# Prompt attention on the full 128-row array: key residuals stacked on both partition halves, value and compressed products over a whole group pair, and the SBUF overlays and loads that follow

A Trainium2 kernel in raw Bass, reviewed for correctness before it was run.

## The reference

~~~python
import jax
import jax.numpy as jnp
from jax import lax
import numpy as np
D_MODEL = 1024
BATCH = 1
SEQ = 512
DEPTH = 2
DEC_BATCH = 8
DEC_SEQ = 4
PAST_LEN = 256
PAGE_SIZE = 128
N_MIXERS = 2
CONV_EXPAND = 2
D_CONV = CONV_EXPAND * D_MODEL
CONV_WIDTH = 31
CONV_STATE = CONV_WIDTH - 1
N_HEADS = 16
HEAD_DIM = D_MODEL // N_HEADS
N_KV_GROUPS = 4
HEADS_PER_GROUP = N_HEADS // N_KV_GROUPS
D_ATTN = N_HEADS * HEAD_DIM
D_KV = N_KV_GROUPS * HEAD_DIM
CMP_BLOCK = 32
CMP_STRIDE = 16
CMP_HIDDEN = 2 * HEAD_DIM
SEL_BLOCK = 64
N_SELECT = 16
WINDOW = 512
N_BRANCH = 3
N_KV_SLOTS = 6
N_PAGED_SLOTS = 4
Q_BLOCK = 64
NSA_IN = 2 * D_ATTN + N_KV_SLOTS * D_KV + N_BRANCH * N_HEADS
N_CONV_LAYERS = (DEPTH + 1) // 2
N_NSA_LAYERS = DEPTH // 2
NORM_EPS = 1e-6
FORCE_SCORE = 1e4
kernel_name = "conformer_conv_nsa_hybrid_step"
def rms_norm(x, g):
    xf = x.astype(jnp.float32)
    y = xf * lax.rsqrt(jnp.mean(xf * xf, axis=-1, keepdims=True) + NORM_EPS)
    return (y * g.astype(jnp.float32)).astype(x.dtype)
def layer_norm(x, g, b):
    xf = x.astype(jnp.float32)
    xc = xf - jnp.mean(xf, axis=-1, keepdims=True)
    var = jnp.mean(xc * xc, axis=-1, keepdims=True)
    y = xc * lax.rsqrt(var + NORM_EPS) * g.astype(jnp.float32) + b.astype(jnp.float32)
    return y.astype(x.dtype)
def alibi_slopes():
    h = jnp.arange(1, N_HEADS + 1, dtype=jnp.float32)
    return jnp.exp2(-8.0 * h / N_HEADS).reshape(1, 1, N_KV_GROUPS, HEADS_PER_GROUP, 1)
def masked_softmax(s, mask):
    s = jnp.where(mask, s, -jnp.inf)
    m = jnp.max(s, axis=-1, keepdims=True)
    m = jnp.where(jnp.isfinite(m), m, 0.0)
    e = jnp.where(mask, jnp.exp(s - m), 0.0)
    return e / jnp.maximum(jnp.sum(e, axis=-1, keepdims=True), 1e-30)
def conv_mixer(h, buf, w_in, dw_w, dw_b, ln_g, ln_b, w_out):
    a, gl, z = jnp.split(h @ w_in, 3, axis=-1)
    v = a * jax.nn.sigmoid(gl)
    vp = jnp.concatenate([buf.astype(v.dtype), v], axis=1)
    c = lax.conv_general_dilated(vp, dw_w[:, None, :].astype(vp.dtype), window_strides=(1,), padding="VALID",
                                 dimension_numbers=("NWC", "WIO", "NWC"), feature_group_count=D_CONV) + dw_b
    c = jax.nn.silu(layer_norm(c, ln_g, ln_b))
    y = (c * jax.nn.silu(z)) @ w_out
    return y, vp[:, -CONV_STATE:]
def nsa_project(h, w_in):
    b, t = h.shape[:2]
    u = h @ w_in
    q, z, kv, gl = jnp.split(u, [D_ATTN, 2 * D_ATTN, 2 * D_ATTN + N_KV_SLOTS * D_KV], axis=-1)
    return (q.reshape(b, t, N_HEADS, HEAD_DIM), z,
            kv.reshape(b, t, N_KV_SLOTS, N_KV_GROUPS, HEAD_DIM),
            gl.reshape(b, t, N_HEADS, N_BRANCH))
def compress(k, pe, w1, w2):
    n_cmp = (k.shape[1] - CMP_BLOCK) // CMP_STRIDE + 1
    idx = jnp.arange(n_cmp)[:, None] * CMP_STRIDE + jnp.arange(CMP_BLOCK)[None, :]
    kb = k[:, idx] + pe[:, None, :]
    hid = jax.nn.silu(jnp.einsum("bclgd,ldh->bcgh", kb, w1))
    c_end = jnp.arange(n_cmp) * CMP_STRIDE + (CMP_BLOCK - 1)
    return jnp.einsum("bcgh,hd->bcgd", hid, w2), c_end
def to_blocks(k):
    b, t = k.shape[:2]
    return k.reshape(b, t // SEL_BLOCK, SEL_BLOCK, N_KV_GROUPS, HEAD_DIM).transpose(0, 3, 1, 2, 4)
def nsa_core(q, gate_logit, q_pos, kc, vc, c_end, ks_blk, vs_blk, kw, vw, w_pos):
    b, nq = q.shape[:2]
    n_sb = ks_blk.shape[2]
    scale = HEAD_DIM ** -0.5
    slopes = alibi_slopes()
    qg = q.reshape(b, nq, N_KV_GROUPS, HEADS_PER_GROUP, HEAD_DIM)
    dist_c = q_pos[:, None] - c_end[None, :]
    s_c = (jnp.einsum("bqghd,bcgd->bqghc", qg, kc).astype(jnp.float32) * scale
           - slopes * dist_c[None, :, None, None, :].astype(jnp.float32))
    p_c = masked_softmax(s_c, (dist_c >= 0)[None, :, None, None, :])
    o_c = jnp.einsum("bqghc,bcgd->bqghd", p_c.astype(vc.dtype), vc)
    blk = jnp.arange(n_sb)
    c_start = c_end - (CMP_BLOCK - 1)
    overlap = ((c_start[:, None] < (blk[None, :] + 1) * SEL_BLOCK)
               & (c_end[:, None] >= blk[None, :] * SEL_BLOCK)).astype(jnp.float32)
    imp = jnp.einsum("bqghc,cj->bqgj", p_c, overlap)
    cur = (q_pos // SEL_BLOCK)[:, None]
    forced = (blk[None, :] == 0) | (blk[None, :] == cur) | (blk[None, :] == cur - 1)
    eligible = blk[None, :] <= cur
    score = jnp.where(forced[None, :, None, :], FORCE_SCORE, imp)
    score = jnp.where(eligible[None, :, None, :], score, -jnp.inf)
    top_s, top_i = lax.top_k(score, min(N_SELECT, n_sb))
    bi = jnp.arange(b)[:, None, None, None]
    gi = jnp.arange(N_KV_GROUPS)[None, None, :, None]
    k_sel = ks_blk[bi, gi, top_i]
    v_sel = vs_blk[bi, gi, top_i]
    n_keys = top_i.shape[-1] * SEL_BLOCK
    key_pos = top_i[..., None] * SEL_BLOCK + jnp.arange(SEL_BLOCK)
    dist_s = q_pos[None, :, None, None, None] - key_pos
    s_s = (jnp.einsum("bqghd,bqgnld->bqghnl", qg, k_sel).astype(jnp.float32) * scale
           - slopes[..., None] * dist_s[:, :, :, None].astype(jnp.float32))
    mask_s = (jnp.isfinite(top_s)[..., None] & (dist_s >= 0)).reshape(b, nq, N_KV_GROUPS, 1, n_keys)
    p_s = masked_softmax(s_s.reshape(b, nq, N_KV_GROUPS, HEADS_PER_GROUP, n_keys), mask_s)
    o_s = jnp.einsum("bqghm,bqgmd->bqghd", p_s.astype(v_sel.dtype),
                     v_sel.reshape(b, nq, N_KV_GROUPS, n_keys, HEAD_DIM))
    dist_w = q_pos[:, None] - w_pos[None, :]
    s_w = (jnp.einsum("bqghd,bwgd->bqghw", qg, kw).astype(jnp.float32) * scale
           - slopes * dist_w[None, :, None, None, :].astype(jnp.float32))
    mask_w = ((dist_w >= 0) & (dist_w <= WINDOW) & (w_pos[None, :] >= 0))[None, :, None, None, :]
    p_w = masked_softmax(s_w, mask_w)
    o_w = jnp.einsum("bqghw,bwgd->bqghd", p_w.astype(vw.dtype), vw)
    g = jax.nn.sigmoid(gate_logit.astype(jnp.float32)).reshape(b, nq, N_KV_GROUPS, HEADS_PER_GROUP, N_BRANCH, 1)
    o = g[..., 0, :] * o_c + g[..., 1, :] * o_s + g[..., 2, :] * o_w
    return o.reshape(b, nq, D_ATTN).astype(q.dtype)
def nsa_prompt(h, w_in, w_out, pe, w1, w2):
    bsz, t = h.shape[:2]
    q, z, kv, gl = nsa_project(h, w_in)
    kc, c_end = compress(kv[:, :, 0], pe[0], w1[0], w2[0])
    vc, _ = compress(kv[:, :, 1], pe[1], w1[1], w2[1])
    ks_blk = to_blocks(kv[:, :, 2])
    vs_blk = to_blocks(kv[:, :, 3])
    kvw = jnp.concatenate([jnp.zeros((bsz, WINDOW, 2, N_KV_GROUPS, HEAD_DIM), kv.dtype), kv[:, :, 4:6]], axis=1)
    n_qb = t // Q_BLOCK
    qb = q.reshape(bsz, n_qb, Q_BLOCK, N_HEADS, HEAD_DIM).swapaxes(0, 1)
    glb = gl.reshape(bsz, n_qb, Q_BLOCK, N_HEADS, N_BRANCH).swapaxes(0, 1)
    def block(args):
        i, q_i, g_i = args
        qs = i * Q_BLOCK
        q_pos = qs + jnp.arange(Q_BLOCK)
        w = lax.dynamic_slice_in_dim(kvw, qs, WINDOW + Q_BLOCK, axis=1)
        w_pos = qs - WINDOW + jnp.arange(WINDOW + Q_BLOCK)
        return nsa_core(q_i, g_i, q_pos, kc, vc, c_end, ks_blk, vs_blk, w[:, :, 0], w[:, :, 1], w_pos)
    o = lax.map(block, (jnp.arange(n_qb), qb, glb)).swapaxes(0, 1).reshape(bsz, t, D_ATTN)
    y = (o * jax.nn.silu(z)) @ w_out
    return y, kv[:, :, :N_PAGED_SLOTS], kv[:, t - min(WINDOW, t):, 4:6]
def nsa_sample(h, cache_kv, li, page_table, win_buf, w_in, w_out, pe, w1, w2):
    s = h.shape[1]
    past = page_table.shape[1] * PAGE_SIZE
    q, z, kv, gl = nsa_project(h, w_in)
    q_pos = past + jnp.arange(s)
    total = past + s
    n_sb = -(-total // SEL_BLOCK)
    sel_pad = n_sb * SEL_BLOCK - total
    win_keep = win_buf.shape[1]
    w_pos = past - win_keep + jnp.arange(win_keep + s)
    def one_seq(args):
        pages, kv_i, q_i, g_i, wb_i = args
        past_kv = cache_kv[li, pages].reshape(past, N_PAGED_SLOTS, N_KV_GROUPS, HEAD_DIM)
        full = jnp.concatenate([past_kv.astype(kv_i.dtype), kv_i[:, :N_PAGED_SLOTS]], axis=0)[None]
        kc, c_end = compress(full[:, :, 0], pe[0], w1[0], w2[0])
        vc, _ = compress(full[:, :, 1], pe[1], w1[1], w2[1])
        sel = jnp.pad(full[:, :, 2:4], ((0, 0), (0, sel_pad), (0, 0), (0, 0), (0, 0)))
        w = jnp.concatenate([wb_i.astype(kv_i.dtype), kv_i[:, 4:6]], axis=0)[None]
        o = nsa_core(q_i[None], g_i[None], q_pos, kc, vc, c_end, to_blocks(sel[:, :, 0]), to_blocks(sel[:, :, 1]),
                     w[:, :, 0], w[:, :, 1], w_pos)
        return o[0]
    o = lax.map(one_seq, (page_table, kv, q, gl, win_buf))
    y = (o * jax.nn.silu(z)) @ w_out
    new_win = jnp.concatenate([win_buf.astype(kv.dtype), kv[:, :, 4:6]], axis=1)[:, -win_keep:]
    return y, kv[:, :, :N_PAGED_SLOTS], new_win
def setup_inputs(seed: int = 0) -> dict:
    key = jax.random.key(seed)
    ks = jax.random.split(key, 24)
    nrm = lambda k, shape, sc: jax.random.normal(k, shape, jnp.float32) * sc
    n_pages = PAST_LEN // PAGE_SIZE
    n_used = DEC_BATCH * n_pages
    n_pool = (5 * n_used + 3) // 4
    perm = jax.random.permutation(ks[0], n_pool)
    page_table = perm[:n_used].reshape(DEC_BATCH, n_pages).astype(jnp.int32)
    win_keep = min(WINDOW, PAST_LEN)
    return {
        "x_prompt": nrm(ks[1], (BATCH, SEQ, D_MODEL), 1.0),
        "x_sample": nrm(ks[2], (DEC_BATCH, DEC_SEQ, D_MODEL), 1.0),
        "cache_kv": nrm(ks[3], (N_NSA_LAYERS, n_pool, PAGE_SIZE, N_PAGED_SLOTS, N_KV_GROUPS, HEAD_DIM), 1.0),
        "state_kv_win": nrm(ks[4], (N_NSA_LAYERS, DEC_BATCH, win_keep, 2, N_KV_GROUPS, HEAD_DIM), 1.0),
        "state_conv": nrm(ks[5], (N_CONV_LAYERS, DEC_BATCH, CONV_STATE, D_CONV), 0.5),
        "page_table": page_table,
        "norm_g": 1.0 + nrm(ks[6], (DEPTH, D_MODEL), 0.02),
        "final_norm_g": 1.0 + nrm(ks[7], (D_MODEL,), 0.02),
        "conv_w_in": nrm(ks[8], (N_CONV_LAYERS, D_MODEL, 3 * D_CONV), D_MODEL ** -0.5),
        "conv_dw_w": nrm(ks[9], (N_CONV_LAYERS, CONV_WIDTH, D_CONV), CONV_WIDTH ** -0.5),
        "conv_dw_b": nrm(ks[10], (N_CONV_LAYERS, D_CONV), 0.02),
        "conv_ln_g": 1.0 + nrm(ks[11], (N_CONV_LAYERS, D_CONV), 0.02),
        "conv_ln_b": nrm(ks[12], (N_CONV_LAYERS, D_CONV), 0.02),
        "conv_w_out": nrm(ks[13], (N_CONV_LAYERS, D_CONV, D_MODEL), D_CONV ** -0.5),
        "nsa_w_in": nrm(ks[14], (N_NSA_LAYERS, D_MODEL, NSA_IN), D_MODEL ** -0.5),
        "nsa_w_out": nrm(ks[15], (N_NSA_LAYERS, D_ATTN, D_MODEL), D_ATTN ** -0.5),
        "nsa_cmp_pe": nrm(ks[16], (N_NSA_LAYERS, 2, CMP_BLOCK, HEAD_DIM), 0.1),
        "nsa_cmp_w1": nrm(ks[17], (N_NSA_LAYERS, 2, CMP_BLOCK, HEAD_DIM, CMP_HIDDEN), (CMP_BLOCK * HEAD_DIM) ** -0.5),
        "nsa_cmp_w2": nrm(ks[18], (N_NSA_LAYERS, 2, CMP_HIDDEN, HEAD_DIM), CMP_HIDDEN ** -0.5),
    }
def reference(x_prompt, x_sample, cache_kv, state_kv_win, state_conv, page_table, norm_g, final_norm_g,
              conv_w_in, conv_dw_w, conv_dw_b, conv_ln_g, conv_ln_b, conv_w_out,
              nsa_w_in, nsa_w_out, nsa_cmp_pe, nsa_cmp_w1, nsa_cmp_w2):
    xp, xs = x_prompt, x_sample
    kv_p, kv_s, win_p, win_s, conv_p, conv_s = [], [], [], [], [], []
    for layer in range(DEPTH):
        j = layer // N_MIXERS
        hp = rms_norm(xp, norm_g[layer])
        hs = rms_norm(xs, norm_g[layer])
        if layer % N_MIXERS == 0:
            conv_args = (conv_w_in[j], conv_dw_w[j], conv_dw_b[j], conv_ln_g[j], conv_ln_b[j], conv_w_out[j])
            zero_buf = jnp.zeros((xp.shape[0], CONV_STATE, D_CONV), xp.dtype)
            yp, cp = conv_mixer(hp, zero_buf, *conv_args)
            ys, cs = conv_mixer(hs, state_conv[j], *conv_args)
            conv_p.append(cp)
            conv_s.append(cs)
        else:
            nsa_args = (nsa_w_in[j], nsa_w_out[j], nsa_cmp_pe[j], nsa_cmp_w1[j], nsa_cmp_w2[j])
            yp, kp, wp = nsa_prompt(hp, *nsa_args)
            ys, kq, wq = nsa_sample(hs, cache_kv, j, page_table, state_kv_win[j], *nsa_args)
            kv_p.append(kp)
            kv_s.append(kq)
            win_p.append(wp)
            win_s.append(wq)
        xp = xp + yp
        xs = xs + ys
    y_prompt = rms_norm(xp, final_norm_g)
    y_sample = rms_norm(xs, final_norm_g)
    kv_prompt = jnp.stack(kv_p)
    kv_sample = jnp.stack(kv_s)
    win_prompt = jnp.stack(win_p)
    win_sample = jnp.stack(win_s)
    conv_prompt = jnp.stack(conv_p)
    conv_sample = jnp.stack(conv_s)
    return (y_prompt, y_sample, kv_prompt, kv_sample, win_prompt, win_sample, conv_prompt, conv_sample)
_drawn_inputs = setup_inputs
def setup_inputs(seed=0):
    import zlib
    import numpy as np
    out = dict(_drawn_inputs(seed))
    spreads = {}
    factors = {'final_norm_g': 2.865,
     'conv_dw_b': 3.995,
     'conv_ln_g': 7.023,
     'conv_ln_b': 8.0,
     'nsa_cmp_pe': 3.658}
    for name, (base, spread) in spreads.items():
        noise = np.random.default_rng([zlib.crc32(name.encode()), seed]).standard_normal(out[name].shape)
        drawn = base * np.exp(spread * noise) if base else spread * noise
        out[name] = jnp.asarray(drawn.astype(out[name].dtype))
    for name, factor in factors.items():
        out[name] = (out[name] * factor).astype(out[name].dtype)
    return out
~~~

## The kernel before

This version passed the check below.

Parts that the change does not touch are left out, as marked.

~~~python
import numpy as np
import concourse.bass as bass
from concourse import mybir
from contextlib import ExitStack
F32 = mybir.dt.float32
F32R = mybir.dt.float32r
I32 = mybir.dt.int32
ACT = mybir.ActivationFunctionType
ALU = mybir.AluOpType
AX = mybir.AxisListType
P = 128
D = 1024
KT = D // P
NP_, NS_ = 512, 32
T = NP_ + NS_
TA = 256
TB = T - TA
Q = T // 4
SEQS, STEPS = 8, 4
DC = 2048
CT = DC // P
TAPS = 31
STATE = TAPS - 1
PTAPS = 16
PTAPS_LAST = 24
NSH = 4
NCG = 4
GW = NP_ + PTAPS_LAST - NSH
CSTEPS = TAPS - PTAPS + 2
EPS = 1e-6
HEADS, HD, GROUPS = 16, 64, 4
HPG = HEADS // GROUPS
PAST, PAGE = 256, 128
NPG = PAST // PAGE
SEL = 64
CSTRIDE, CBLK = 16, 32
NCP = (NP_ - CBLK) // CSTRIDE + 1
NCS = (PAST + STEPS - CBLK) // CSTRIDE + 1
NEG = -1e30
FLOOR = -1e28
GL = HEADS * 3
VTOK = 2 * GROUPS * HD + GL
VH = VTOK // 2
FT_KV, FT_Q, FT_Z = 8, 8, 8
FT = FT_KV + FT_Q + FT_Z
NKEY = PAST + NS_
BASE = 16512
# ... lines 48 to 51 left out
SAMPLE_WIN = 8
# ... lines 53 to 55 left out
def build(nc, io):
    ctx = ExitStack()
    with ctx:
        def at(name, shape, offset, dt=F32):
            return nc.alloc_sbuf_tensor_at(name, shape, dt, offset=offset)
        def sem(name):
            return ctx.enter_context(nc.semaphore(name))
        ROW = T * 4
        o = BASE
        X = at("X", [P, KT, T], o); o += KT * ROW
        SM = o; o += 12288
        HR = o; o += KT * ROW
# ... lines 68 to 70 left out
        NR = 229344 - 4 * ROW
# ... lines 72 to 77 left out
        SMT = s
# ... lines 79 to 81 left out
        SMX = s
# ... lines 83 to 90 left out
        C = at("C", [P, CT, T], G0)
# ... lines 92 to 96 left out
        VS = at("VS", [P, CT, SEQS, STATE + STEPS], s); s += CT * SEQS * (STATE + STEPS) * 4
        VP = at("VP", [P, 2, STATE + NP_], s); s += 2 * 2176
# ... lines 99 to 103 left out
        G = at("G", [P, NCG, GW], s); s += NCG * GW * 4
        assert s <= 229344
        Ch = at("Ch", [P, CT, T], G1, F32R)
        Cl = at("Cl", [P, CT, T], G0, F32R)
        ringC = at("ringC", [P, 3, CT, P], RINGA)
        ringCl = at("ringCl", [P, 3, CT, P], RINGA, F32R)
        ringCh = [at(f"ringCh{i}", [P, CT, P], o, F32R) for i, o in enumerate((HR, W1R, W1R + CT * P * 4))]
        s = VSR = RINGA + 2 * 3 * KT * P * 4
        ringE = at("ringE", [P, 3, KT, P], s); s += 3 * KT * P * 4
        BIAS = s
# ... lines 114 to 118 left out
        WTOK = s
# ... lines 120 to 122 left out
        PCT = at("PCT", [HD, 8, NP_], s); s += KT * VTOK * 4
        KK = at("KK", [P, 2, GROUPS, NP_ // 2], s)
        S = at("S", [P, 4, NP_], s); s += 4 * NP_ * 4
        assert s <= NR - 2048
        cache_cmp = at("cache_cmp", [P, 2, SEQS * GROUPS, P], G1)
        cache_sel = at("cache_sel", [P, SEQS, NPG, 4 * P], G1)
        s = RINGA - 2048
        KTm = at("KTm", [P, 2, 2, T], s); s += 4 * ROW
        V = at("V", [P, 5, VTOK], s); s += 5 * VTOK * 4
        PTR = s
        PT = at("PT", [P, 2, NP_], s); s += 2 * NP_ * 4
        kcs = at("kcs", [P, 2, P], s); s += 2 * P * 4
        kcp = at("kcp", [P, 2, 32], s); s += 2 * 32 * 4
        KN = at("KN", [P, 4, NS_], s); s += 4 * NS_ * 4
        assert s <= VSR
        H2 = at("H2", [P, KT, T], G0 + KT * ROW)
        Hl = at("Hl", [P, KT, T], G0 + KT * ROW, F32R)
        Hlz = at("Hlz", [P, KT, T], G1, F32R)
        ringEl = at("ringEl", [P, 3, KT, P], VSR, F32R)
        ringEh = [at("ringEh0", [P, KT, P], BIAS, F32R), at("ringEh1", [P, KT, P], PTR, F32R)]
        wtokl = at("wtokl", [P, KT, VTOK], WTOK, F32R)
        wtokh = at("wtokh", [P, KT - 1, VTOK], G0, F32R)
        wtokh_last = at("wtokh_last", [P, VTOK], SMT, F32R)
        QT = at("QT", [P, 8, T], G0)
        ZT = at("ZT", [P, 8, T], G0 + KT * ROW)
        WOq = at("WOq", [P, 4, KT, P], G0)
        W1 = at("W1", [P, 2, CBLK // 2, P], W1R)
        cbias = at("cbias", [P, 4, NP_], W1R)
        SX = at("SX", [P, 4, NP_], W1R + 4 * NP_ * 4)
        KS = [at("KS0", [P, GROUPS, NP_], W1R, F32R), at("KS1", [P, GROUPS, NP_], VSR, F32R)]
        KTl = at("KTl", [P, 2, 2, T], RINGA - 2048, F32R)
        QS = [at("QS0", [P, NP_], NR - 2048, F32R), at("QS1", [P, NP_], PTR + NP_ * 4, F32R)]
        PTB = at("PTB", [P, 2, 4, NP_], HR)
        cache_win = at("cache_win", [P, SEQS, 8 * P], HR)
        s = NR
        hp = at("hp", [P, 2, GROUPS, 32], s); s += 2 * GROUPS * 32 * 4
        hs = at("hs", [P, 2, GROUPS, SEQS * 16], s); s += 2 * SEQS * GROUPS * 16 * 4
        sbias = at("sbias", [P, 2, 2, NKEY + P], NR)
        s = SMT
        vcd = at("vcd", [HD, 2, P], s)
        s = SMX
        dist = at("dist", [P, NP_], s); s += NP_ * 4
        qblk = at("qblk", [P, SEQS, 2, 32], s); s += SEQS * 2 * 32 * 4
        slopes = at("slopes", [P, 8, 2], s); s += 64
        pe_in = at("pe_in", [P, 2, CBLK // 2], s); s += 128
        pe_hid = at("pe_hid", [P, 2], s); s += 32
        W2 = at("W2", [P, 2, HD], s); s += 512
        headsel = at("headsel", [P, 2, GL], s); s += 2 * GL * 4
        gates_c = at("gates_c", [P, 4, HEADS], s); s += 4 * HEADS * 4
        gates_sw = at("gates_sw", [P, 4, HEADS * 2], s); s += 4 * HEADS * 8
        gpair = at("gpair", [P, 4, 2, 2], s); s += 64
        nmax = at("nmax", [P, 16], s); s += 64
        rsum = at("rsum", [P, 16], s); s += 64
        gsc = at("gsc", [P, 16], s); s += 64
        m16 = at("m16", [P, HEADS], s); s += 64
        s16 = at("s16", [P, HEADS], s); s += 64
        grow = at("grow", [P, 2, 2, 3], s); s += 64
        tick = at("tick", [1, 16], s); s += 64
        ptick = at("ptick", [P, 2], s); s += 32
        one = at("one", [P, 1], s)
        scrap = at("scrap", [P, 2], s + 32); s += 64
        pages = at("pages", [1, SEQS * NPG], s, I32); s += 64
        assert s <= HR, (s, HR)
        OS = at("OS", [P, 4, P], NR - 2048)
        gtmp = at("gtmp", [P, 2, 2, GL], NR - 2048)
        ps = ctx.enter_context(nc.psum_tensor("ps", [P, 8, 512], F32))
        def halves(i):
            return ((ps[:, 2 * i, 0:TA], slice(0, TA)), (ps[:, 2 * i + 1, 0:TB], slice(TA, T)))
        def prompt_of(i):
            return ps[:, 2 * i:2 * i + 2, 0:TA]
# ... lines 193 to 281 left out
        hid_ready = sem("hid_ready")
        pads2_set = sem("pads2_set")
        comp_done = sem("comp_done")
        comp_kept = sem("comp_kept")
        q_kept = sem("q_kept")
        qblk_ready = sem("qblk_ready")
        zt_ready = sem("zt_ready")
        cs_done = sem("cs_done")
        cs_step = sem("cs_step")
        cs_exp = sem("cs_exp")
        cs_t = sem("cs_t")
        cs_kept = sem("cs_kept")
        kh_ready = sem("kh_ready")
        kh1_ready = sem("kh1_ready")
        kl_ready = sem("kl_ready")
        qh_set = sem("qh_set")
        ql_set = sem("ql_set")
        pc_set = sem("pc_set")
        bias_set = sem("bias_set")
        qk_done = sem("qk_done")
        sc_ready = sem("sc_ready")
        exp_ready = sem("exp_ready")
        gate_set = sem("gate_set")
        inv_ready = sem("inv_ready")
        p_ready = sem("p_ready")
        t_done = sem("t_done")
        pt_kept = sem("pt_kept")
        pv_done = sem("pv_done")
        ss_done = sem("ss_done")
        ss_ready = sem("ss_ready")
        ss_exp = sem("ss_exp")
        ss_step = sem("ss_step")
        ss_t = sem("ss_t")
        ss_pt = sem("ss_pt")
        ss_pv = sem("ss_pv")
        os_kept = sem("os_kept")
        og_sample = sem("og_sample")
# ... lines 319 to 334 left out
        def _(sp):
# ... lines 336 to 398 left out
            def load_cache_cmp(i):
                page = sp.value_load(pages[0:1, i:i + 1], min_val=0, max_val=io["cache_cmp"].shape[0] - 1)
                q, pg = divmod(i, NPG)
                for kv in range(2):
                    sp.dma_start(cache_cmp[:, kv, q::SEQS, pg * SEL:(pg + 1) * SEL],
                                 io["cache_cmp"][bass.ds(page, 1), :, kv].rearrange("o p g t -> (o p) g t")).then_inc(cmp_in, 16)
            for n in range(3, FT):
                sp.wait_ge(f_done, n - 2)
                sp.dma_start(ringE[:, n % 3], io["w_f"][n]).then_inc(wE_in[n % 3], 16)
                if n < 5:
                    sp.dma_start(W1[:, n - 3], io["w1"][:, n - 3]).then_inc(w1_in, 16)
                if 7 <= n < 11:
                    for i in range(4 * (n - 7), 4 * (n - 7) + 4):
                        load_cache_cmp(i)
                if n == FT_KV + 3:
                    sp.wait_ge(kv_kept, FT_KV)
                    sp.wait_ge(v_kept, 5)
                    sp.dma_start(io["kv_cmp"], KK[:]).then_inc(kk_stored, 16)
                    sp.dma_start(io["kv_cmp_s"], KN[:]).then_inc(stored, 16)
                    sp.dma_start(io["k_new"], KTm[:]).then_inc(k_stored, 16)
                    sp.dma_start(io["v_new"][:, 0:4], V[:, 0:4, 0:2 * GROUPS * HD]).then_inc(stored, 16)
                    sp.dma_start(io["v_new"][0:NS_, 4], V[0:NS_, 4, 0:2 * GROUPS * HD]).then_inc(stored, 16)
                    sp.wait_ge(hid_done, 2)
                    sp.dma_start(cbias[:], io["cbias"]).then_inc(cbias_in, 16)
            sp.wait_ge(f_done, FT)
            sp.dma_start(w_o(4), io["w_o"][4]).then_inc(wO_in[4], 16)
            for i in range(SEQS * NPG):
                page = sp.value_load(pages[0:1, i:i + 1], min_val=0, max_val=io["cache_sel"].shape[0] - 1)
                sp.dma_start(cache_sel[:, i // NPG, i % NPG, :],
                             io["cache_sel"][bass.ds(page, 1)].rearrange("o p n -> (o p) n")).then_inc(sel_in, 16)
            sp.dma_start(sbias[:], io["sbias"]).then_inc(sbias_in, 16)
            sp.dma_start(io["win_s"], io["win_state"]).then_inc(stored, 16)
            sp.wait_ge(ql_set, 16)
            for n in range(4):
                sp.dma_start(w_o(n), io["w_o"][n]).then_inc(wO_in[n], 16)
            sp.wait_ge(pc_set, 8)
            sp.dma_start(w_o(5), io["w_o"][5]).then_inc(wO_in[5], 16)
            sp.wait_ge(qk_done, 128)
            for n in range(6, KT):
                sp.dma_start(w_o(n), io["w_o"][n]).then_inc(wO_in[n], 16)
            sp.wait_ge(pv_done, 32)
            sp.dma_start(cache_win[:], io["cache_win"]).then_inc(win_in, 16)
            for k in range(KT):
                sp.wait_ge(y_ready, k + 1)
                sp.dma_start(io["y"][:, k], X[:, k]).then_inc(stored, 16)
            sp.wait_ge(stored, 16 * (4 + KT))
            sp.wait_ge(store_p, 16)
        @block.tensor
        def _(pe):
            def add_up(bank, row, first, last, n=Q):
                for j in range(4):
                    mm = nc.tensor.matmul(ps[32 * j:32 * j + 32, bank, 0:n], ones[:, 0:32], row[:, n * j:n * j + n],
                                          start=first, stop=last)
                return mm
            def spread(bank, row4, n=Q):
                for j in range(4):
                    mm = nc.tensor.matmul(ps[:, bank + j, 0:n], ones[32 * j:32 * j + 1, :], row4[32 * j:32 * j + 1, 0:n],
                                          start=True, stop=True)
                return mm
            pe.wait_ge(ones_set, 1)
# ... lines 459 to 463 left out
            def split_product(dst_of, wh, wl, xh, xl, first, last):
                for w, x, begins, ends in ((wh, xh, first, False), (wh, xl, False, False), (wl, xh, False, last)):
                    for dst, cols in dst_of:
                        mm = nc.tensor.matmul(dst, w, x[:, cols], start=begins, stop=ends)
                return mm
            def project(c, par, j, pair, done):
# ... lines 470 to 481 left out
            def add_taps(c, diags):
# ... lines 483 to 486 left out
                for q, d in enumerate(diags):
                    for j in range(NCG):
                        mm = nc.tensor.matmul(ps[32 * j:32 * j + 32, 6], d[:, j, :], G[:, j, NSH * q:NSH * q + NP_],
                                              start=(q == 0), stop=(q == len(diags) - 1))
                mm.then_inc(taps_done, 1)
# ... lines 492 to 590 left out
            pe.wait_ge(w1_in, 32)
            pe.wait_ge(cmp_in, 32 * SEQS * NPG)
            pe.wait_ge(v_kept, 4)
            for kv in range(2):
# ... lines 595 to 629 left out
            for g in range(GROUPS):
                rows = slice(HD * (g % 2), HD * (g % 2) + HD)
                nc.tensor.matmul(ps[rows, 0, 32 * (g // 2):32 * (g // 2) + 32], W2[:, 0, :], hp[:, 0, g, :],
                                 start=True, stop=True)
                nc.tensor.matmul(ps[rows, 1, P * (g // 2):P * (g // 2) + P], W2[:, 0, :], hs[:, 0, g],
                                 start=True, stop=True)
                nc.tensor.matmul(ps[32 * (g % 2):32 * (g % 2) + 32, 4, HD * (g // 2):HD * (g // 2) + HD],
                                 hp[:, 1, g, :], W2[:, 1, :], start=True, stop=True)
                mm = nc.tensor.matmul(ps[:, 5, HD * g:HD * g + HD], hs[:, 1, g], W2[:, 1, :],
                                      start=True, stop=True)
            mm.then_inc(comp_done, 1)
            for i in range(2, FT_Q):
                q_or_z(FT_KV + i)
            def compressed_transpose(t):
# ... lines 644 to 646 left out
                for i in range(8):
                    mm = nc.tensor.transpose(ps[0:HD, 6 + i // 4, P * (i % 4):P * (i % 4) + P],
                                             S[:, t, HD * i:HD * i + HD], ident[:])
                mm.then_inc(cs_t, 1)
            q_or_z(FT_KV + FT_Q)
            pe.wait_ge(q_kept, FT_Q)
            for t in range(4):
                if t >= 1:
                    pe.wait_ge(cs_step, 9 * t - 8)
                for h in range(HEADS):
                    g, j = divmod(h, HPG)
                    rows = slice(HD * (g % 2), HD * (g % 2) + HD)
                    col = P * (g // 2) + 32 * j
                    mm = nc.tensor.matmul(ps[:, 4 + g % 2, col:col + 32], QT[rows, HPG * (g // 2) + j, t * P:(t + 1) * P],
                                          kcp[rows, g // 2, :], start=True, stop=True)
                mm.then_inc(cs_done, 1)
                if t >= 1:
                    q_or_z(FT_KV + FT_Q + 2 * t)
                if t >= 1:
                    compressed_transpose(t - 1)
                q_or_z(FT_KV + FT_Q + 2 * t + 1)
            compressed_transpose(3)
            pe.wait_ge(zt_ready, FT_Z)
            def qk(i, u, gp):
                r, b, t = u // 8, u % 8 // 4, u % 4
                rows, n = slice(HD * r, HD * r + HD), (t + 1) * P
                if u % 8 == 0:
                    pe.wait_ge(ql_set, 2 * i + r + 1)
                if u % 4 == 0 and not reaches(i, 1):
                    pe.wait_ge(kl_ready, 2 * b + 2)
                if u >= 4 or reaches(i, 1):
                    pe.wait_ge(sc_ready, 16 * i + u - 3)
                nc.tensor.matmul(ps[:, u % 4, 0:n], QS[r][:, t * P:(t + 1) * P], KS[b][:, 2 * gp + r, 0:n],
                                 start=True, stop=False)
                nc.tensor.matmul(ps[:, u % 4, 0:n], QS[r][rows, t * P:(t + 1) * P], KTl[rows, b, gp, 0:n],
                                 start=False, stop=True).then_inc(qk_done, 1)
            def transpose(i, u):
                t = u % 4
                pe.wait_ge(p_ready, 16 * i + u + 1)
                if u >= 2 or reaches(i, 1):
                    pe.wait_ge(pt_kept, 16 * i + u - 1)
                for k in range(t + 1):
                    mm = nc.tensor.transpose(ps[:, 4 + u % 2, P * k:P * k + P], weights_at(u)[:, P * k:P * k + P], ident[:])
                mm.then_inc(t_done, 1)
            def pv(i, n, gp):
                r, b, k = n // 8, n % 8 // 4, n % 4
                out = ps[HD * r:HD * r + HD, 6 + r]
                if n % 8 == 0:
                    nc.tensor.matmul(out, vcd[:, gp, HD * r:HD * r + HD], PT[0:HD, 0, :], start=True, stop=False)
                if k == 0:
                    pe.wait_ge(pt_kept, 16 * i + n + 4)
                v = b * GROUPS * HD + (2 * gp + r) * HD
                mm = nc.tensor.matmul(out[:, P * k:NP_], V[:, k, v:v + HD], PTB[:, b, k, P * k:NP_],
                                      start=False, stop=(b == 1 and k == 3))
                if k == 3:
                    mm.then_inc(pv_done, 1)
            def attend(i, gp, last_gp):
                for u in range(16):
                    if u >= 4:
                        transpose(i, u - 4)
                    elif reaches(i, 1):
                        transpose(i - 1, u + 12)
                    if u == 8:
                        if reaches(i, 1):
                            pe.wait_ge(og, 2 * i - 1)
                        else:
                            pe.wait_ge(cs_kept, 4)
                        pe.wait_ge(pc_set, i + 1)
                    elif u == 0 and reaches(i, 2):
                        pe.wait_ge(og, 2 * i - 2)
                    qk(i, u, gp)
                    if u >= 8:
                        pv(i, u - 8, gp)
                    elif reaches(i, 1):
                        pv(i - 1, u + 8, last_gp)
            attend(0, 0, 0)
            attend(1, 0, 0)
            with pe.Fori(2, 4) as i:
                attend(i, 0, 0)
            attend(4, 1, 0)
            with pe.Fori(5, 8) as i:
                attend(i, 1, 1)
            for u in range(8):
                if u < 4:
                    transpose(7, u + 12)
                if u == 0:
                    pe.wait_ge(og, 14)
                pv(7, u + 8, 1)
            pe.wait_ge(qblk_ready, 1)
            pe.wait_ge(sel_in, 16 * SEQS * NPG)
            def sample_scores(v):
                gp, sg, br = sample_unit(v)
# ... lines 739 to 744 left out
                for q in range(4):
                    s_ = 4 * sg + q
                    rows = slice(32 * q, 32 * q + 32)
                    if br == 0:
                        mm = nc.tensor.matmul(ps[rows, v % 2, 0:P], qblk[:, s_, gp, :], kcs[:, gp, :], start=True, stop=True)
                        continue
                    keys = (cache_sel[:, s_, :, gp * P:gp * P + P] if br == 1
                            else cache_win[:, s_, gp * PAST:(gp + 1) * PAST])
                    nc.tensor.matmul(ps[rows, v % 2, 0:PAST], qblk[:, s_, gp, :], keys, start=True, stop=True)
                    mm = nc.tensor.matmul(ps[rows, v % 2, PAST:NKEY], qblk[:, s_, gp, :], KTm[:, br - 1, gp, NP_:T],
                                          start=True, stop=True)
                mm.then_inc(ss_done, 1)
            def sample_transpose(v):
# ... lines 758 to 761 left out
                for k in range(1 if br == 0 else 2):
                    mm = nc.tensor.transpose(ps[:, 2 + v % 2, P * k:P * k + P], S[:, v % 4, P * k:P * k + P], ident[:])
                if br:
                    mm = nc.tensor.transpose(ps[0:NS_, 2 + v % 2, PAST:PAST + P], S[:, v % 4, PAST:NKEY], ident[:])
                mm.then_inc(ss_t, 1)
            def sample_pv(v):
# ... lines 768 to 775 left out
                if br == 0:
                    nc.tensor.matmul(out[:, 0:P], vcs[:, gp * P:(gp + 1) * P], PT[:, v % 2, 0:P],
                                     start=True, stop=False).then_inc(ss_pv, 1)
                    return
                vnew = (br - 1) * GROUPS * HD + gp * P
# ... lines 781 to 846 left out
        def _(act):
# ... lines 848 to 985 left out
            for t in range(4):
# ... lines 987 to 993 left out
                if t == 3:
                    act.wait_ge(cs_step, 9 * 3 + 1)
                    for r in range(2):
                        for half in range(2):
                            nc.scalar.activation(KS[0][HD * half:HD * half + HD, r::2, :],
                                                 KTm[HD * r:HD * r + HD, 0, :, 0:NP_], ACT.Copy).then_inc(kh_ready, 1)
                z_tile(2 * t + 1)
            keep_compressed(3)
# ... lines 1002 to 1047 left out
        def _(dve):
# ... lines 1049 to 1059 left out
            def low_h1(k):
                dve.wait_ge(h1h_ready, k + 1)
                nc.vector.tensor_tensor(Xl[:, k, :], X[:, k, :], Hh[:, k, :].bitcast(F32), ALU.subtract).then_inc(h1l_ready, 1)
            inverse_variance(1, 7, D, KT)
            dve.wait_ge(rstd_ready, 1)
# ... lines 1065 to 1116 left out
            for c in range(CT):
                nc.vector.tensor_tensor(quarters(C[:, c, :]), quarters(C[:, c, :]), ps[:, 4:8, 0:Q],
                                        ALU.subtract).then_inc(centered, 1)
            inverse_variance(2, 0, DC, KT + CT)
            dve.wait_ge(rstd_ready, 2)
# ... lines 1122 to 1125 left out
            for c in range(CT + 4):
                if c < CT:
                    scale(c)
                if c >= 4:
                    dve.wait_ge(ch_ready, c - 3)
                    nc.vector.tensor_tensor(Cl[:, c - 4, :], C[:, c - 4, :], Ch[:, c - 4, :].bitcast(F32),
                                            ALU.subtract).then_inc(cl_ready, 1)
            def low_wC(n):
                dve.wait_ge(wCh_ready, n + 1)
                nc.vector.tensor_tensor(ringCl[:, n % 3], ringC[:, n % 3], ringCh[n % 3][:].bitcast(F32),
                                        ALU.subtract).then_inc(wCl_ready, 1)
            low_wC(2)
            for n in range(KT):
# ... lines 1139 to 1150 left out
            def low_wE(n):
# ... lines 1152 to 1154 left out
                nc.vector.tensor_tensor(ringEl[:, n % 3], ringE[:, n % 3], ringEh[n % 2][:].bitcast(F32),
                                        ALU.subtract).then_inc(wEl_ready, 1)
            def low_h(k):
                dve.wait_ge(hh_ready, k + 1)
                nc.vector.tensor_tensor(Hl[:, k, :], H2[:, k, :], Hh[:, k, :].bitcast(F32), ALU.subtract).then_inc(hl_ready, 1)
            for k in range(KT):
                normalized(H2[:, k, :], X[:, k, :], gains[:, 1, k:k + 1], ps[:, 4:8, 0:Q]).then_inc(h2_ready, 1)
# ... lines 1162 to 1164 left out
            for n in range(FT_KV):
                dve.wait_ge(wTh_ready, n + 1)
                wh = wtokh[:, n, :] if n < KT - 1 else wtokh_last[:]
                nc.vector.tensor_tensor(wtokl[:, n, :], wtok[:, n, :], wh.bitcast(F32), ALU.subtract).then_inc(wTl_ready, 1)
                if n < FT_KV - 1:
                    low_wE(n + 2)
# ... lines 1171 to 1178 left out
                else:
                    b, gp = divmod(n - 4, 2)
                    nc.vector.tensor_copy(split(KTm[:, b, gp, 0:NP_]), prompt_of(n % 4))
                    nc.vector.tensor_copy(KTm[:, b, gp, NP_:T], sample_of(n % 4)).then_inc(kv_kept, 1)
            low_wE(FT_KV + 1)
            dve.wait_ge(small_in, 96)
# ... lines 1185 to 1198 left out
            for r in range(2):
                rows = slice(32 * r, 32 * r + 32)
                op = nc.vector.tensor_copy(vcd[rows, :, HD * r:HD * r + HD],
                                           ps[rows, 4, 0:2 * HD].rearrange("p (g d) -> p g d", g=2))
            op.then_inc(comp_kept, 1)
# ... lines 1204 to 1207 left out
            for gp in range(2):
                for r in range(2):
                    rows = slice(HD * r, HD * r + HD)
                    for j in range(HPG):
                        op = nc.vector.tensor_copy(qblk[rows, :, gp, 16 * r + 4 * j:16 * r + 4 * j + 4],
                                                   QT[rows, HPG * gp + j, NP_:T].rearrange("p (s t) -> p s t", s=SEQS))
            op.then_inc(qblk_ready, 1)
            dve.wait_ge(kk_stored, 16)
            dve.wait_ge(cbias_in, 16)
            dve.wait_ge(gates_ready, 1)
            for t in range(4):
# ... lines 1219 to 1229 left out
                nc.vector.tensor_tensor(Sh, Sh, m16[:].unsqueeze(2).to_broadcast([P, HEADS, 32]),
                                        ALU.subtract).then_inc(cs_step, 1)
                dve.wait_ge(cs_exp, t + 1)
                nc.vector.tensor_reduce(s16[:], Sh, AX.X, ALU.add).then_inc(cs_step, 1)
                dve.wait_ge(cs_step, 9 * t + 5)
                nc.vector.tensor_scalar(s16[:], s16[:], 1e-30, None, ALU.max).then_inc(cs_step, 1)
                dve.wait_ge(cs_step, 9 * t + 6)
                nc.vector.reciprocal(s16[:], s16[:]).then_inc(cs_step, 1)
                dve.wait_ge(cs_step, 9 * t + 7)
                nc.vector.tensor_tensor(s16[:], s16[:], gates_c[:, t, :], ALU.mult).then_inc(cs_step, 1)
                dve.wait_ge(cs_step, 9 * t + 8)
                nc.vector.tensor_tensor(Sh, Sh, s16[:].unsqueeze(2).to_broadcast([P, HEADS, 32]),
                                        ALU.mult).then_inc(cs_step, 1)
                low_wE(FT_KV + FT_Q + 2 * t + 2)
            dve.wait_ge(k_stored, 16)
            dve.wait_ge(f_done, FT - 1)
            for r in range(2):
                for half in range(2):
                    nc.vector.tensor_copy(KS[1][HD * half:HD * half + HD, r::2, :],
                                          KTm[HD * r:HD * r + HD, 1, :, 0:NP_]).then_inc(kh1_ready, 1)
            def low_keys(b):
                dve.wait_ge(kh1_ready if b else kh_ready, 4)
                for r in range(2):
                    rows = slice(HD * r, HD * r + HD)
                    nc.vector.tensor_tensor(KTl[rows, b, :, 0:NP_], KTm[rows, b, :, 0:NP_],
                                            KS[b][rows, r::2, :].bitcast(F32), ALU.subtract).then_inc(kl_ready, 1)
            low_keys(0)
            low_keys(1)
            def score(i, u):
                r, n = u // 8, (u % 4 + 1) * P
                if u % 8 == 0:
                    dve.wait_ge(bias_set, 2 * i + r + 1)
                dve.wait_ge(qk_done, 16 * i + u + 1)
                if u >= 8 or reaches(i, 1):
                    dve.wait_ge(t_done, 16 * i + u - 7)
                nc.vector.memset(tick[:, u:u + 1], 0.0)
                nc.vector.tensor_tensor_reduce(weights_at(u)[:, 0:n], ps[:, u % 4, 0:n], bias[:, r, NP_ - n:NP_], -1.0, 3e38,
                                               ALU.add, ALU.min, nmax[:, u:u + 1]).then_inc(sc_ready, 1)
            def invert(i, u):
                dve.wait_ge(exp_ready, 16 * i + u + 1)
                nc.vector.reciprocal(gsc[:, u:u + 1], rsum[:, u:u + 1]).then_inc(inv_ready, 1)
            def normalize(i, u):
                r, b, t = u // 8, u % 8 // 4, u % 4
                if u == 0:
# ... lines 1274 to 1282 left out
            def gate_head(i, r):
                rows = slice(HD * r, HD * r + HD)
                dve.wait_ge(pv_done, 4 * i + 2 * r + 2)
                nc.vector.tensor_tensor(ZT[rows, i, 0:NP_], ps[rows, 6 + r, :], ZT[rows, i, 0:NP_], ALU.mult).then_inc(og, 1)
# ... lines 1287 to 1331 left out
            def sample_copy(v):
# ... lines 1333 to 1335 left out
                if sample_unit(v)[2] == 0:
                    nc.vector.tensor_copy(PT[:, v % 2, 0:P], ps[:, 2 + v % 2, 0:P]).then_inc(ss_pt, 1)
                else:
                    nc.vector.tensor_copy(PT[:, v % 2, 0:PAST], ps[:, 2 + v % 2, 0:PAST])
                    nc.vector.tensor_copy(PT[0:NS_, v % 2, PAST:PAST + P], ps[0:NS_, 2 + v % 2, PAST:PAST + P]).then_inc(ss_pt, 1)
            def sample_keep(m):
                w = m % 4
# ... lines 1343 to 1394 left out
        def _(pool):
            def tile(c, par):
# ... lines 1397 to 1412 left out
                pool.wait_ge(pool_step, 7 * c + 6)
                nc.gpsimd.tensor_tensor(C[:, c, NP_:T], prod[:, 0, :], prod[:, 1, :], ALU.add).then_inc(pool_step, 1)
            pool.wait_ge(ones_set, 1)
            def diagonals(c, par, ptaps=PTAPS):
# ... lines 1417 to 1425 left out
            def low_wA(c, par, j):
                pool.wait_ge(wAh_ready, 3 * c + j + 1)
                nc.gpsimd.tensor_tensor(ringAl[:, par, j], ringA[:, par, j], ringAh[:, j].bitcast(F32),
                                        ALU.subtract).then_inc(wAl_ready, 1)
            def tile_and_next(c, par):
                low_wA(c + 1, 1 - par, 0)
# ... lines 1432 to 1447 left out
            for n in range(2):
                pool.wait_ge(wCh_ready, n + 1)
                nc.gpsimd.tensor_tensor(ringCl[:, n], ringC[:, n], ringCh[n][:].bitcast(F32),
                                        ALU.subtract).then_inc(wCl_first, 1)
            for c in range(CT):
                pool.wait_ge(activated, c + 1)
                nc.gpsimd.tensor_tensor(C[:, c, :], C[:, c, :], Z1[:, c, :], ALU.mult).then_inc(c_gated, 1)
            for n in range(2):
                pool.wait_ge(wEh_ready, n + 1)
                nc.gpsimd.tensor_tensor(ringEl[:, n], ringE[:, n], ringEh[n][:].bitcast(F32),
                                        ALU.subtract).then_inc(wEl_first, 1)
            pool.wait_ge(h2_ready, KT)
            nc.gpsimd.memset(hp[:, :, :, NCP:32], 0.0)
            nc.gpsimd.memset(hs[:].rearrange("p v g (s c) -> p (v g s) c", c=16)[:, :, NCS:16], 0.0).then_inc(pads2_set, 1)
            pool.wait_ge(tok_done, 5)
            pool.wait_ge(store_p, 16)
            pool.wait_ge(conv_step, conv_steps_to(CT - 1))
            nc.gpsimd.memset(vcd[:], 0.0)
            nc.gpsimd.memset(qblk[:], 0.0).then_inc(zeros_set, 1)
            pool.wait_ge(small_in, 96)
            pool.wait_ge(q_kept, FT_Q)
            pool.wait_ge(grow_kept, 3)
            def head(i, r):
                rows, other = slice(HD * r, HD * r + HD), slice(HD - HD * r, 2 * HD - HD * r)
                if reaches(i, 1):
                    pool.wait_ge(qk_done, 16 * i + 8 * r - 8)
                if r and not reaches(i, 1):
                    pool.wait_ge(f_done, FT)
                if r or reaches(i, 1):
                    pool.wait_ge(bias_set, 2 * i + r)
                nc.gpsimd.tensor_copy(QS[r][rows, :], QT[rows, i, 0:NP_]).then_inc(qh_set, 1)
                pool.wait_ge(qh_set, 2 * i + r + 1)
                nc.gpsimd.tensor_tensor(ptick[other, r:r + 1], ones[other, 0:1], ones[other, 0:1], ALU.mult)
                nc.gpsimd.tensor_tensor(QS[r][other, :], QT[rows, i, 0:NP_], QS[r][rows, :].bitcast(F32),
                                        ALU.subtract).then_inc(ql_set, 1)
                if reaches(i, 1):
                    pool.wait_ge(sc_ready, 16 * i + 8 * r - 8)
                elif r == 0:
                    pool.wait_ge(f_done, FT - 1)
                pool.wait_ge(ql_set, 2 * i + r + 1)
                nc.gpsimd.tensor_tensor(bias[:, r, :], dist[:], slopes[:, i, r:r + 1].to_broadcast([P, NP_]),
                                        ALU.mult).then_inc(bias_set, 1)
            def compressed(i):
                if reaches(i, 1):
                    pool.wait_ge(pv_done, 4 * i - 1)
                else:
                    pool.wait_ge(cs_kept, 4)
                pool.wait_ge(bias_set, 2 * i + 2)
                nc.gpsimd.tensor_copy(PT[0:HD, 0, :], PCT[:, i, :]).then_inc(pc_set, 1)
            def step(i):
                head(i, 0)
                head(i, 1)
                compressed(i)
            step(0)
            with pool.Fori(1, 8) as i:
                step(i)
def feature_major(xp, xs):
    x = np.concatenate([xp.reshape(NP_, D), xs.reshape(NS_, D)], axis=0)
    return np.ascontiguousarray(x.T.reshape(KT, P, T).transpose(1, 0, 2))
def by_partition(v, n):
    return np.ascontiguousarray(v.reshape(n, P).T)
def shape_constants():
    out = {}
    slope = np.exp2(-8.0 * np.arange(1, HEADS + 1) / HEADS).astype(np.float32)
    by_step = np.array([[slope[8 * (i // 4) + 4 * r + i % 4] for r in range(2)] for i in range(8)], np.float32)
    out["slopes"] = np.ascontiguousarray(np.broadcast_to(by_step, (P, 8, 2)))
# ... lines 1514 to 1540 left out
def kernel(x_prompt, x_sample, cache_kv, state_kv_win, state_conv, page_table, norm_g, final_norm_g,
# ... lines 1542 to 1545 left out
    A = np.asarray
# ... lines 1547 to 1593 left out
    for n, a in arrays.items():
        io[n] = nc.dram_tensor(f"in_{n}", a.shape, mybir.dt.from_np(a.dtype), kind="ExternalInput").ap()
    for n, shape in outs.items():
        io[n] = nc.dram_tensor(f"out_{n}", shape, F32, kind="ExternalOutput").ap()
# ... lines 1598 to 1618 left out
~~~

## The change

The change makes the score-correction and value matmuls of prompt attention use all 128 contraction rows and all 128 output columns instead of half the array. The low parts of the keys are stored on both partition halves: `KL[0]` reuses the `KTm` bytes and `KL[1]` borrows the last two sequences' slots of `cache_sel`. The correction therefore multiplies by high and low queries together, and the value product covers both groups of a pair, with only the wanted rows read back. The four page loads whose space is borrowed move behind the last score matmul, and the padding rows of `vcd` and `PT` are zeroed.

~~~diff
--- before.py
+++ after.py
@@ -149,18 +149,18 @@
         W1 = at("W1", [P, 2, CBLK // 2, P], W1R)
         cbias = at("cbias", [P, 4, NP_], W1R)
         SX = at("SX", [P, 4, NP_], W1R + 4 * NP_ * 4)
         KS = [at("KS0", [P, GROUPS, NP_], W1R, F32R), at("KS1", [P, GROUPS, NP_], VSR, F32R)]
-        KTl = at("KTl", [P, 2, 2, T], RINGA - 2048, F32R)
+        KL = [at("KL0", [P, 2, 2, T], RINGA - 2048, F32R), at("KL1", [P, 2, 2, NP_], G1 + 6 * NPG * 4 * P * 4, F32R)]
         QS = [at("QS0", [P, NP_], NR - 2048, F32R), at("QS1", [P, NP_], PTR + NP_ * 4, F32R)]
         PTB = at("PTB", [P, 2, 4, NP_], HR)
         cache_win = at("cache_win", [P, SEQS, 8 * P], HR)
         s = NR
         hp = at("hp", [P, 2, GROUPS, 32], s); s += 2 * GROUPS * 32 * 4
         hs = at("hs", [P, 2, GROUPS, SEQS * 16], s); s += 2 * SEQS * GROUPS * 16 * 4
         sbias = at("sbias", [P, 2, 2, NKEY + P], NR)
         s = SMT
-        vcd = at("vcd", [HD, 2, P], s)
+        vcd = at("vcd", [P, 2, P], s)
         s = SMX
         dist = at("dist", [P, NP_], s); s += NP_ * 4
         qblk = at("qblk", [P, SEQS, 2, 32], s); s += SEQS * 2 * 32 * 4
         slopes = at("slopes", [P, 8, 2], s); s += 64
@@ -296,8 +296,9 @@
         kl_ready = sem("kl_ready")
         qh_set = sem("qh_set")
         ql_set = sem("ql_set")
         pc_set = sem("pc_set")
+        pt_zeroed = sem("pt_zeroed")
         bias_set = sem("bias_set")
         qk_done = sem("qk_done")
         sc_ready = sem("sc_ready")
         exp_ready = sem("exp_ready")
@@ -421,20 +422,24 @@
                     sp.wait_ge(hid_done, 2)
                     sp.dma_start(cbias[:], io["cbias"]).then_inc(cbias_in, 16)
             sp.wait_ge(f_done, FT)
             sp.dma_start(w_o(4), io["w_o"][4]).then_inc(wO_in[4], 16)
-            for i in range(SEQS * NPG):
+            def load_cache_sel(i):
                 page = sp.value_load(pages[0:1, i:i + 1], min_val=0, max_val=io["cache_sel"].shape[0] - 1)
                 sp.dma_start(cache_sel[:, i // NPG, i % NPG, :],
                              io["cache_sel"][bass.ds(page, 1)].rearrange("o p n -> (o p) n")).then_inc(sel_in, 16)
+            for i in range(6 * NPG):
+                load_cache_sel(i)
             sp.dma_start(sbias[:], io["sbias"]).then_inc(sbias_in, 16)
             sp.dma_start(io["win_s"], io["win_state"]).then_inc(stored, 16)
             sp.wait_ge(ql_set, 16)
             for n in range(4):
                 sp.dma_start(w_o(n), io["w_o"][n]).then_inc(wO_in[n], 16)
             sp.wait_ge(pc_set, 8)
             sp.dma_start(w_o(5), io["w_o"][5]).then_inc(wO_in[5], 16)
             sp.wait_ge(qk_done, 128)
+            for i in range(6 * NPG, SEQS * NPG):
+                load_cache_sel(i)
             for n in range(6, KT):
                 sp.dma_start(w_o(n), io["w_o"][n]).then_inc(wO_in[n], 16)
             sp.wait_ge(pv_done, 32)
             sp.dma_start(cache_win[:], io["cache_win"]).then_inc(win_in, 16)
@@ -668,18 +673,18 @@
             compressed_transpose(3)
             pe.wait_ge(zt_ready, FT_Z)
             def qk(i, u, gp):
                 r, b, t = u // 8, u % 8 // 4, u % 4
-                rows, n = slice(HD * r, HD * r + HD), (t + 1) * P
+                n = (t + 1) * P
                 if u % 8 == 0:
                     pe.wait_ge(ql_set, 2 * i + r + 1)
                 if u % 4 == 0 and not reaches(i, 1):
-                    pe.wait_ge(kl_ready, 2 * b + 2)
+                    pe.wait_ge(kl_ready, 4 * b + 4)
                 if u >= 4 or reaches(i, 1):
                     pe.wait_ge(sc_ready, 16 * i + u - 3)
                 nc.tensor.matmul(ps[:, u % 4, 0:n], QS[r][:, t * P:(t + 1) * P], KS[b][:, 2 * gp + r, 0:n],
                                  start=True, stop=False)
-                nc.tensor.matmul(ps[:, u % 4, 0:n], QS[r][rows, t * P:(t + 1) * P], KTl[rows, b, gp, 0:n],
+                nc.tensor.matmul(ps[:, u % 4, 0:n], QS[r][:, t * P:(t + 1) * P], KL[r][:, b, gp, 0:n],
                                  start=False, stop=True).then_inc(qk_done, 1)
             def transpose(i, u):
                 t = u % 4
                 pe.wait_ge(p_ready, 16 * i + u + 1)
@@ -689,15 +694,15 @@
                     mm = nc.tensor.transpose(ps[:, 4 + u % 2, P * k:P * k + P], weights_at(u)[:, P * k:P * k + P], ident[:])
                 mm.then_inc(t_done, 1)
             def pv(i, n, gp):
                 r, b, k = n // 8, n % 8 // 4, n % 4
-                out = ps[HD * r:HD * r + HD, 6 + r]
+                out = ps[:, 6 + r]
                 if n % 8 == 0:
-                    nc.tensor.matmul(out, vcd[:, gp, HD * r:HD * r + HD], PT[0:HD, 0, :], start=True, stop=False)
+                    nc.tensor.matmul(out, vcd[:, gp, :], PT[:, 0, :], start=True, stop=False)
                 if k == 0:
                     pe.wait_ge(pt_kept, 16 * i + n + 4)
-                v = b * GROUPS * HD + (2 * gp + r) * HD
-                mm = nc.tensor.matmul(out[:, P * k:NP_], V[:, k, v:v + HD], PTB[:, b, k, P * k:NP_],
+                v = b * GROUPS * HD + gp * P
+                mm = nc.tensor.matmul(out[:, P * k:NP_], V[:, k, v:v + P], PTB[:, b, k, P * k:NP_],
                                       start=False, stop=(b == 1 and k == 3))
                 if k == 3:
                     mm.then_inc(pv_done, 1)
             def attend(i, gp, last_gp):
@@ -710,8 +715,9 @@
                         if reaches(i, 1):
                             pe.wait_ge(og, 2 * i - 1)
                         else:
                             pe.wait_ge(cs_kept, 4)
+                            pe.wait_ge(pt_zeroed, 1)
                         pe.wait_ge(pc_set, i + 1)
                     elif u == 0 and reaches(i, 2):
                         pe.wait_ge(og, 2 * i - 2)
                     qk(i, u, gp)
@@ -1248,12 +1254,15 @@
                     nc.vector.tensor_copy(KS[1][HD * half:HD * half + HD, r::2, :],
                                           KTm[HD * r:HD * r + HD, 1, :, 0:NP_]).then_inc(kh1_ready, 1)
             def low_keys(b):
                 dve.wait_ge(kh1_ready if b else kh_ready, 4)
-                for r in range(2):
+                for r in (1, 0):
                     rows = slice(HD * r, HD * r + HD)
-                    nc.vector.tensor_tensor(KTl[rows, b, :, 0:NP_], KTm[rows, b, :, 0:NP_],
-                                            KS[b][rows, r::2, :].bitcast(F32), ALU.subtract).then_inc(kl_ready, 1)
+                    if r == 0:
+                        dve.wait_ge(kl_ready, 4 * b + 2)
+                    for half in (1, 0):
+                        nc.vector.tensor_tensor(KL[r][HD * half:HD * half + HD, b, :, 0:NP_], KTm[rows, b, :, 0:NP_],
+                                                KS[b][rows, r::2, :].bitcast(F32), ALU.subtract).then_inc(kl_ready, 1)
             low_keys(0)
             low_keys(1)
             def score(i, u):
                 r, n = u // 8, (u % 4 + 1) * P
@@ -1491,8 +1500,9 @@
                 if reaches(i, 1):
                     pool.wait_ge(pv_done, 4 * i - 1)
                 else:
                     pool.wait_ge(cs_kept, 4)
+                    nc.gpsimd.memset(PT[HD:P, 0, :], 0.0).then_inc(pt_zeroed, 1)
                 pool.wait_ge(bias_set, 2 * i + 2)
                 nc.gpsimd.tensor_copy(PT[0:HD, 0, :], PCT[:, i, :]).then_inc(pc_set, 1)
             def step(i):
                 head(i, 0)
~~~

## The check

The check is the build for the chip, then a run in the instruction-level simulator with its race detector on. The run must end, and the outputs must be finite and agree with the reference within bounds. The ways it can end:

A. it passes
B. a data race: two accesses to the same memory (SBUF, PSUM or DRAM) that nothing orders, a PSUM bank conflict among them
C. a semaphore race: a wait that different increments can meet, or an increment or clear that is not ordered with a wait and can change what the wait sees
D. deadlock or hang: instructions wait on each other for ever, whether the build finds the cycle, the simulator stops, or the run times out
E. NaN or inf turns up in an output or on the way
F. wrong values: finite, but they differ from the reference by more than the check allows
G. a read of memory that was never written or still holds another tile's data, or an access out of bounds
H. the build refuses the kernel: no space, an operand or instruction that the hardware rules do not allow, or a check of the builder such as low-precision accumulation
I. the chip stops the program with an error

## The review, before the run

**Space for `KL[1]`.** It starts at `G1 + 6 * NPG * 4 * P * 4` = G1 + 24576 and takes 2·2·512·4 = 8192 bytes. It ends at G1 + 32768, exactly the end of `cache_sel`.
- `Hlz`, which the last z tile still reads, ends at G1 + 17408, so the two do not meet.
- The old tenant is `cache_cmp`. PE reads it before the later q and z projections, and DVE waits `f_done, FT - 1` before `low_keys`.
- The next tenant is pages 12 to 15 of `cache_sel`. They load after `sp.wait_ge(qk_done, 128)`, and 8 trips × 16 units = 128.
- Pages 0 to 11 fill only the first 24576 bytes.

**Deadlock from the moved loads.** PE waits `sel_in, 16 * SEQS * NPG` only after all attention. SP needs `ql_set` 16, `pc_set` 8 and `qk_done` 128 before the last four loads, and all of these come earlier. The total is still 16 loads.

**`KL[0]` over `KTm`.** `k_stored` precedes the overwrite. `kh_ready` 4 and `kh1_ready` 4 cover the copies that read `KTm`. Only columns 0:NP_ are overwritten, so the sample keys in NP_:T survive.

For each b, the r=1 operations read rows 64–127 and write `KL[1]`. Then `dve.wait_ge(kl_ready, 4 * b + 2)` precedes the r=0, half=1 write into rows 64–127. Next, half=1 reads `KTm` rows 0–63, and half=0 overwrites those rows in place with no wait between them.

This write-after-read is the place that deserves the least trust. Both operations sit on the in-order Vector queue. The Trainium skill's page "VectorE: DVE Perf Modes" reports stale data for read-after-write, but says an instruction whose output start quadrant differs from the previous one is held until earlier ones finish. Here the output goes from quadrant 2 to quadrant 0, so half=0 is held. Values are therefore safe. What remains is a detector that demands a semaphore even for this; the explicit wait before r=0 shows the author was cautious about the same hazard.

**Counts of `kl_ready`.** There are four increments per b. PE waits 4 for b=0 and 8 for b=1, and DVE's own waits are 2 and 6. All are reached in order.

**Score arithmetic.** `QS[r]` holds the high query on `rows` and the low one on `other`. `KL[r]` holds the same residual on both halves. The second matmul gives (Qh+Ql)·Kl, a slightly better product. The index `[b, gp]` matches `KS[b][:, 2 * gp + r]`.

**Value product.** `v = b * GROUPS * HD + gp * P` covers groups 2gp and 2gp+1. Output rows HD·r belong to group 2gp+r, and `gate_head` reads just `ps[rows, 6 + r, :]`.
- The block-diagonal `vcd` sends PT rows 0–31 to columns 0–63 and rows 32–63 to columns 64–127.
- The other output half is finite and unread.

**Banks 6 and 7.** Each r keeps its own bank, now on all partitions. `og` 2i−1, 2i−2 and 14 still guard reuse. `cs_kept` 4 and `zt_ready` cover earlier readers of both banks.

**Uninitialised rows.** `memset(vcd[:])` now covers 128 partitions behind `tok_done` 5, which frees `wtokh_last`. It reaches PE through the existing chain for `vcd`.
- `PT[HD:P, 0, :]` is zeroed once, and PE waits `pt_zeroed` before the first product.
- That memory also holds `ringEh[1]`, used for n=23. `head(0, 1)` waits `f_done, FT` earlier on the same queue.
- `QS[1]` is `PT[:, 1]`, so the attention never dirties slot 0's upper half.
- Sample-phase writes to `PT` follow PE's transposes.

**Legality.** DVE input pairs start on the same partition. Matmul shapes are 128×128 by at most 512 columns, within one bank. Score operands remain F32R and value operands F32.

Chances: A 0.66, B 0.20, C 0.02, D 0.02, E 0.01, F 0.03, G 0.03, H 0.02, I 0.01.

Forecast: A

## The result

The version failed with a data race.

~~~text
RaceCondition: Serialization hazard (Pool instruction with Q7 core 4 writing SBUF partitions 64-79 then Pool instruction with Q7 core 0 writing SBUF partitions 64-79): the earlier instruction is Pool instruction #261 and engine Pool is only synchronized with Pool instructions through #260 when the current instruction issues; two Q7 cores both reading, or both writing, the same 16 SBUF partitions at the same time can corrupt data and hang the Pool engine (seen on trn2 hardware). Make the Pool engine wait for the earlier instruction's completion before it issues the current one.
Earlier instruction:
I-10341 :  PL TensorTensor wait:S[ql_set]>=2 out=[dt.float32@bias_86_set+512:[[1024, 128], [1, 512]]] in=[dt.float32@dist_130_set:[[512, 128], [1, 512]], dt.float32@slopes_132_set+1:[[16, 128], [0, 512]]] op=AluOpType.mult  update:S[bias_set]++1
Current instruction:
I-10343 :  PL Memset wait:S[cs_kept]>=4 out=[dt.float32@PT_99_set+65536:[[1024, 64], [1, 512]]] mode=Const constant=0  update:S[pt_zeroed]++1
~~~

## The repair

A later version passed the same check. Against the failing version:

~~~diff
--- before.py
+++ after.py
@@ -1495,20 +1495,22 @@
                     pool.wait_ge(f_done, FT - 1)
                 pool.wait_ge(ql_set, 2 * i + r + 1)
                 nc.gpsimd.tensor_tensor(bias[:, r, :], dist[:], slopes[:, i, r:r + 1].to_broadcast([P, NP_]),
                                         ALU.mult).then_inc(bias_set, 1)
             def compressed(i):
                 if reaches(i, 1):
                     pool.wait_ge(pv_done, 4 * i - 1)
                 else:
                     pool.wait_ge(cs_kept, 4)
+                pool.wait_ge(bias_set, 2 * i + 2)
+                if not reaches(i, 1):
                     nc.gpsimd.memset(PT[HD:P, 0, :], 0.0).then_inc(pt_zeroed, 1)
-                pool.wait_ge(bias_set, 2 * i + 2)
+                    pool.wait_ge(pt_zeroed, 1)
                 nc.gpsimd.tensor_copy(PT[0:HD, 0, :], PCT[:, i, :]).then_inc(pc_set, 1)
             def step(i):
                 head(i, 0)
                 head(i, 1)
                 compressed(i)
             step(0)
             with pool.Fori(1, 8) as i:
                 step(i)
 def feature_major(xp, xs):
~~~

## Why

The fault is where the new memset sits in Pool's queue. In `compressed(i)` the failing version reads, in order: `pool.wait_ge(cs_kept, 4)`, `nc.gpsimd.memset(PT[HD:P, 0, :], 0.0).then_inc(pt_zeroed, 1)`, `pool.wait_ge(bias_set, 2 * i + 2)`, then the copy into `PT[0:HD, 0, :]`. The wait for Pool's own last result stands after the memset, so it gates the copy and not the memset.

The trip can be counted out. The `else` branch belongs to `step(0)`, which runs `head(0, 0)`, `head(0, 1)`, `compressed(0)`. The last Pool work of `head(0, 1)` is the multiply into `bias[:, r, :]` with r = 1. The message agrees: its wait is `ql_set>=2`, which is 2·0 + 1 + 1, and its output offset of 512 is `bias[:, 1, :]`. That instruction covers 128 partitions. The memset's offset is 65536; at 1024 elements per partition that is partition 64, with 64 partitions.

The message gives partitions 64-79 of the multiply to Q7 core 4 and partitions 64-79 of the memset to core 0. The cores are therefore counted from each instruction's first partition. Two different cores write one 16-partition group, and the queue does not hold one back for the other. The Trainium skill's page "GPSIMD Engine Reference" says the same of consecutive Pool instructions: a core starts the next one when its own share is done, whatever the others still do.

Before the memset, Pool has waited for `ql_set` to reach 2, which the tool counts as synchronisation through #260. The multiply is #261. The memset's only wait is `cs_kept>=4`, and the tool does not find the multiply's completion in it. The objection is about shared partitions, not shared bytes: the two outputs are different tensors, `bias` and `PT`.

In the repair, the moved line `pool.wait_ge(bias_set, 2 * i + 2)` removes the fault. For i = 0 it asks for 2. `head(0, 0)` and `head(0, 1)` each add one, so the memset issues only after both multiplies are complete. This is the wait the message asks for and a real ordering. It cannot hang, because both increments come earlier in Pool's own code. The condition `if not reaches(i, 1):` only keeps the memset in trip 0 now that the wait stands above it.

The added `pool.wait_ge(pt_zeroed, 1)` orders the memset before the copy into rows 0 to 63. By the message's counting, cores 0 to 3 serve both instructions, on disjoint partitions, so the reported rule does not call for it. The repair without that line is not run.

PE's wait on `pt_zeroed`, the `KL` overlay, the moved page loads, the wider `vcd` and the in-place order in `low_keys` have no part in the fault. The repair leaves them alone, and that version passes.

The evidence does not settle how far the two instructions would overlap in time.

## On a chip

The tool message says two Q7 cores writing the same 16 partitions at once can corrupt data and hang the Pool engine, and that this was seen on trn2 hardware, so harm on a chip is possible. That rests on the message alone: the skill page documents stale reads between cores, not this write-against-write case. Nothing shown says how often this kernel's timing would meet it.

## The review in hindsight

The review forecast A. Its 0.20 for B rested on another place, the Vector write-after-read in `low_keys`, which the passing version keeps unchanged.

The step that fell short is "`PT[HD:P, 0, :]` is zeroed once, and PE waits `pt_zeroed` before the first product", together with the remark that `head(0, 1)` waits `f_done, FT` "earlier on the same queue". The new Pool write was checked against its reader on PE and against the former tenant of its bytes. It was never checked against the Pool instruction before it. Both statements are true, and the `f_done` wait does gate what stands below it; but a place later in the queue does not hold one Q7 core back for another core's earlier work.

The code showed the place, though the counting of cores from an instruction's first partition comes from the message. In the diff the memset lands above `pool.wait_ge(bias_set, 2 * i + 2)`, directly behind a 128-partition Pool write, and it starts at `HD`, partition 64.

`head` shows the guarded form. For r = 1 the copy into `QS[r][rows, :]` also starts at partition 64 after a 128-partition multiply, and `pool.wait_ge(bias_set, 2 * i + r)` stands before it. Asking why Pool waits on its own semaphores there could have pointed to the missing wait.

## What to carry to other kernels

When an instruction is added to Pool's queue, compare its start partition and span with every earlier Pool instruction whose completion Pool has not yet waited for; a wait on an older Pool result does not cover a newer instruction. If two differ in start partition and both write, or both read, one 16-partition group, the later one needs a wait that covers the earlier one's completion, even where no byte is shared. A read of bytes that another core wrote needs the same check. An existing Pool wait on a Pool semaphore protects only what stands below it, so a line inserted above it is not protected by it.
